# A change to a kernel

A Trainium2 kernel in raw Bass. Each change is traced through the code before it is run; then its result is given, and at the end why.

## The inputs

From the reference program:

~~~python
D_MODEL = 1024
BATCH = 1
SEQ = 1024
DEPTH = 2
A_HEADS = 8
A_HEAD_DIM = 64
A_WIDTH = A_HEADS * A_HEAD_DIM
IDX_HEADS = 8
IDX_DIM = 64
TOPK_MAX = 256
Q_BLOCK = 128
REL_BUCKETS = 32
REL_MAX_DIST = 128
B_HEADS = 4
B_KEY_DIM = 64
B_VAL_DIM = 128
B_KEY_WIDTH = B_HEADS * B_KEY_DIM
B_VAL_WIDTH = B_HEADS * B_VAL_DIM
GATE_RANK = 16
GATE_NORMALIZER = 16.0
GLA_CHUNK = 64
LRU_WIDTH = D_MODEL
LRU_BLOCKS = 4
LRU_BLOCK_DIM = LRU_WIDTH // LRU_BLOCKS
CONV_WIDTH = 4
LRU_C = 8.0
EPS = 1e-6
N_EVEN = (DEPTH + 1) // 2
N_ODD = DEPTH // 2
EVEN_SPLIT_SIZES = (
    A_WIDTH, A_WIDTH, A_WIDTH, A_WIDTH,
    IDX_HEADS * IDX_DIM, IDX_DIM, IDX_HEADS,
    B_KEY_WIDTH, B_KEY_WIDTH, B_VAL_WIDTH,
    B_VAL_WIDTH, GATE_RANK,
)
EVEN_IN = sum(EVEN_SPLIT_SIZES)
MIX_WIDTH_EVEN = A_WIDTH + B_VAL_WIDTH
kernel_name = "hybrid_dsa_gla_rglru_sandwich"
_drawn_inputs = setup_inputs
def setup_inputs(seed: int = 0) -> dict:
    key = jax.random.key(seed)
    ks = jax.random.split(key, 20)
    f32 = jnp.float32
    def nrm(k, shape, scale):
        return jax.random.normal(k, shape, f32) * scale
    u = jax.random.uniform(ks[16], (N_ODD, LRU_WIDTH), f32, 0.9, 0.999)
    a0 = u ** (1.0 / LRU_C)
    return {
        'x': nrm(ks[0], (BATCH, SEQ, D_MODEL), 1.0),
        'rel_bias': nrm(ks[1], (REL_BUCKETS, A_HEADS), 0.2),
        'pre_norm': 1.0 + nrm(ks[2], (DEPTH, D_MODEL), 0.05),
        'post_norm': 1.0 + nrm(ks[3], (DEPTH, D_MODEL), 0.05),
        'even_w_in': nrm(ks[4], (N_EVEN, D_MODEL, EVEN_IN), D_MODEL ** -0.5),
        'even_gate_w2': nrm(ks[5], (N_EVEN, GATE_RANK, B_KEY_WIDTH), GATE_RANK ** -0.5),
        'even_gate_b2': nrm(ks[6], (N_EVEN, B_KEY_WIDTH), 0.1),
        'even_w_out': nrm(ks[7], (N_EVEN, MIX_WIDTH_EVEN, D_MODEL), MIX_WIDTH_EVEN ** -0.5),
        'odd_w_in': nrm(ks[8], (N_ODD, D_MODEL, 2 * LRU_WIDTH), D_MODEL ** -0.5),
        'odd_conv_w': nrm(ks[9], (N_ODD, CONV_WIDTH, LRU_WIDTH), CONV_WIDTH ** -0.5),
        'odd_conv_b': nrm(ks[10], (N_ODD, LRU_WIDTH), 0.02),
        'odd_w_a': nrm(ks[11], (N_ODD, LRU_BLOCKS, LRU_BLOCK_DIM, LRU_BLOCK_DIM), LRU_BLOCK_DIM ** -0.5),
        'odd_b_a': nrm(ks[12], (N_ODD, LRU_WIDTH), 0.02),
        'odd_w_x': nrm(ks[13], (N_ODD, LRU_BLOCKS, LRU_BLOCK_DIM, LRU_BLOCK_DIM), LRU_BLOCK_DIM ** -0.5),
        'odd_b_x': nrm(ks[14], (N_ODD, LRU_WIDTH), 0.02),
        'odd_lambda': jnp.log(a0) - jnp.log1p(-a0),
        'odd_w_out': nrm(ks[15], (N_ODD, LRU_WIDTH, D_MODEL), LRU_WIDTH ** -0.5),
    }
def setup_inputs(seed=0):
    import zlib
    import numpy as np
    out = dict(_drawn_inputs(seed))
    spreads = {}
    factors = {'rel_bias': 3.087, 'odd_b_a': 22.387, 'odd_b_x': 8.0}
    for name, (base, spread) in spreads.items():
        noise = np.random.default_rng([zlib.crc32(name.encode()), seed]).standard_normal(out[name].shape)
        drawn = base * np.exp(spread * noise) if base else spread * noise
        out[name] = __import__('jax').numpy.asarray(drawn.astype(out[name].dtype))
    for name, factor in factors.items():
        out[name] = (out[name] * factor).astype(out[name].dtype)
    return out
~~~

## The kernel

This version passes the check below. Parts that the changes do not touch are left out, as marked.

~~~python
from contextlib import ExitStack, contextmanager
from itertools import zip_longest
import numpy as np
import concourse.bass as bass
from concourse import mybir
F32 = mybir.dt.float32
F32R = mybir.dt.float32r
BF16 = mybir.dt.bfloat16
I32 = mybir.dt.int32
ALU = mybir.AluOpType
ACT = mybir.ActivationFunctionType
P = 128
T = 1024
D = 1024
NT = T // P
KD = D // P
HALF = 512
A_HEADS, A_DIM = 8, 64
PAIRS = A_HEADS // 2
TOPK = 256
B_HEADS, B_KEY, B_VAL = 4, 64, 128
CHUNK = 64
NCH = T // CHUNK
RANK = 16
BUCKETS, MAX_DIST = 32, 128
NEAR = 2 * P
LRU_BLOCKS = 4
EPS = 1e-6
LRU_C = 8.0
NEG = -3.0e38
AQ, AK, AV, AG = 0, 512, 1024, 1536
IQ, IK, BQ, BV, BG, BLR = 2048, 2560, 2632, 3144, 3656, 4168
IW_BLR_AT = 96
QBS = list(range(TOPK // P, NT))
GROUPS = ([2, 5, 7], [3, 4, 6])
COL = {qb: n for n, qb in enumerate(GROUPS[0] + GROUPS[1])}
BITS = 31
LOGIT_SCALE = (A_DIM ** -0.5, 1.0)
def pieces(w):
    return (1, w) if w <= HALF else (2, w // 2)
class Tally:
    def __init__(self, sem):
        self.sem, self.n = sem, 0
    def __call__(self, ins, by=1):
        ins.then_inc(self.sem, by)
        self.n = self.n + by
        return ins
@contextmanager
def rounds(eng, count, *per_round):
    bases = [t.n for t, _ in per_round]
    with eng.Fori(0, count) as i:
        for (t, step), base in zip(per_round, bases):
            t.n = base + i * step
        yield i
    for (t, step), base in zip(per_round, bases):
        t.n = base + count * step
def build(nc, x, rel_bias, pre_norm, post_norm, even_w_in, even_gate_w2, gate_b2, even_w_out,
          odd_w_in, odd_channels, odd_w_a, odd_w_x, odd_w_out, near_buckets, out):
    ctx = ExitStack()
    KB = 1024
    BASE = 16512
    R0, R1, R2, R3 = BASE, BASE + 64 * KB, BASE + 128 * KB, BASE + 168 * KB
    R4 = R3 + 39424
    def at(name, shape, dt, offset):
        return nc.alloc_sbuf_tensor_at(name, shape, dt, offset=offset)
    def dram(name, shape):
        return nc.dram_tensor(name, shape, F32).ap()
    def sem(name):
        return ctx.enter_context(nc.semaphore(name))
# ... lines 70 to 106 left out
    def score_of(qb):
        return score[:, sc_off[qb]:sc_off[qb] + (qb + 1) * P]
    def mask_of(qb):
        return score_of(qb) if qb in QBS else low_mask[:, qb * P:(2 * qb + 1) * P]
# ... lines 111 to 114 left out
    SM = R1 + 62 * KB + 256
# ... lines 116 to 190 left out
    ps = ctx.enter_context(nc.psum_tensor("ps", [P, 8, HALF], F32))
# ... lines 192 to 197 left out
    def row(a):
        return bass.AP(tensor=a.tensor, offset=a.offset, ap=[[0, P], [1, D]])
    C_AV, C_BV, C_BQK, C_AG, C_BG, C_PAIR, C_WOE, C_ODD, C_WOO = 4, 8, 12, 16, 20, 24, 32, 40, 56
    BQK_ORDER = (0, 2, 1, 3)
    def dst_slot(c):
        return c % 4 if c < C_BQK else c % 2
    N_IQ = C_AV + 1
    FIRST = [(c, hf) for hf in range(2) for c in range(N_IQ)]
    PRODUCTS = [("first", q) for q in range(2 * N_IQ)] + [("iw",)]
# ... lines 207 to 211 left out
    BY_DVE = ("first", "iw", "pair")
    def nth_product(*key):
        return PRODUCTS.index(key)
    def low_count(*key):
        return sum(k[0] in BY_DVE for k in PRODUCTS[:nth_product(*key) + 1])
    def copy_count(*key):
        return sum(k[0] not in BY_DVE for k in PRODUCTS[:nth_product(*key) + 1])
    def last_product(c):
        if c < C_AV:
            return nth_product("first", FIRST.index((c, 1)))
        if c < C_BQK:
            i, n = divmod(c - C_AV, 4)
            return nth_product(("av", "bv")[i], n // 2, NT - 1)
        if c < C_AG:
            return nth_product("bqk", BQK_ORDER[c - C_BQK], 1)
        if c < C_PAIR:
            return nth_product("g", c, 1)
        return nth_product("pair", (c - C_PAIR) // 2, 2 + c % 2)
    def before_in_slot(c):
        return c - 4 if c < C_BQK else (c - 4 if c < C_BQK + 2 else c - 2)
    def gla_at(t):
        turned = 7 * t // 4 + 1
        return turned, turned + 1, min(turned + 3, 15)
    INDEXED = []
# ... lines 236 to 276 left out
    ys_hi, ys_lo, mix2_full, post2_rms, post2_done, x2_ready = (sem(n) for n in ("ys_hi", "ys_lo", "mix2_full", "post2_rms", "post2_done", "x2_ready"))
    dve_step, act_step, pool_step, pe_step = sem("dve_step"), sem("act_step"), sem("pool_step"), sem("pe_step")
    ODD_SEQ = [(0, 0), (0, 1), (1, 0), (1, 1), (0, 2), (0, 3), (2, 0), (2, 1),
               (1, 2), (1, 3), (3, 0), (3, 1), (2, 2), (2, 3), (3, 2), (3, 3)]
    ODD_HALVES = [(0, 0), (1, 0), (0, 1), (1, 1)] + [(i, hf) for i in range(2, len(ODD_SEQ)) for hf in range(2)]
    ODD_BANK = [0, 1, 6, 7]
    W2_BANK = [2, 4, 0, 6]
    def odd_half(n, m, hf):
        return ODD_HALVES.index((ODD_SEQ.index((n, m)), hf))
    def evictions(i):
        conv = sum(ODD_SEQ[c][1] < 2 for c, hf in ODD_HALVES[:i + 1])
        return conv, i + 1 - conv
    S_BANK = [2, 4]
    IX_BANK = [2, 4, 6]
    TURN_BANK = [1, 6]
    def PAIR_BANK(p, f):
        return 7 if (p, f) == (0, 1) else 0
    def keys(qb):
        return max(NEAR, (qb + 1) * P)
    NW = PAIRS * NT
    STEPS = NW + 1
# ... lines 298 to 309 left out
    NU, NG = len(UNITS), len(TURNS)
    def nth(u):
        p, e, qb = UNITS[u]
        return p * NT + qb
    def turns_at(a):
        return [g for u in units_at[a] for g in turns_of[u]] if 0 <= a < STEPS else []
    def unit_of(n, e):
        return UNITS.index((n // NT, e, n % NT))
    def buffer_of(u):
        p, e, qb = UNITS[u]
        return (nth(u) + e) % 2 * 2 + e
# ... lines 321 to 327 left out
    def filler(a):
        return FILLERS[a] if a < len(FILLERS) else []
# ... lines 330 to 352 left out
        def load_x(t):
            sp.dma_start(xt0[:, t, :], x[0, t * P:(t + 1) * P, :]).then_inc(x_in[t], 16)
# ... lines 355 to 375 left out
        def store_gla(t):
            sp.wait_ge(gla_scaled, t + 1)
            sp.dma_start(gla_d[t * P:(t + 1) * P, :], g_st[:, t % 2, :]).then_inc(gla_out[t % 2], 16)
# ... lines 379 to 388 left out
        def load_near(p):
            for e in range(2):
                if p >= 2:
                    sp.wait_ge(near_ready, UNITS.index((p - 2, e, NT - 1)) + 1)
                sp.dma_start(near[:, p % 2 * 2 + e, :], bass.AP(tensor=bias_d.tensor, offset=(2 * p + e) * P * 3 * P + P - 1,
                                                                ap=[[3 * P - 1, P], [1, NEAR]])).then_inc(near_in[p % 2 * 2 + e], 16)
# ... lines 395 to 432 left out
        def load_gates(n):
            for g, w in enumerate((odd_w_a, odd_w_x)):
                sp.dma_start(gw_raw[:, g, :, :], w[0, n].rearrange("(k p) e -> p k e", p=P)).then_inc(gw_in, 16)
# ... lines 436 to 521 left out
        def scale_gla(t):
            pool.wait_ge(gla_norm, t + 1)
            gn = g_st[:, t % 2, :].rearrange("p (h n) -> p h n", h=B_HEADS)
            rs = grstd[:, t * B_HEADS:(t + 1) * B_HEADS].unsqueeze(2).to_broadcast([P, B_HEADS, B_VAL])
            pool.tensor_tensor(gn, gn, rs, ALU.mult).then_inc(gla_scaled, 1)
# ... lines 527 to 532 left out
        def near_bias(u):
            p, e, qb = UNITS[u]
            w = min(NEAR, (qb + 1) * P)
            pool.wait_ge(near_in[p % 2 * 2 + e], 16 * (p // 2 + 1))
            if e:
                pool.wait_ge(s_masked[0], nth(u) + 1)
            elif p:
                pool.wait_ge(s_masked[1], nth(u) - NT + 1)
            dst = mask_of(qb)[:, (qb + 1) * P - w:]
            pool.tensor_tensor(dst, nearm[:, qb, NEAR - w:NEAR], near[:, p % 2 * 2 + e, NEAR - w:NEAR], ALU.add).then_inc(near_ready, 1)
# ... lines 543 to 567 left out
        def low_gates(n):
            pool.wait_ge(gw_hi, n + 1)
            pool.tensor_tensor(gwL[:, :, :, :], gw_raw[:, :, :, :], gwH[:, :, :, :].bitcast(F32), ALU.subtract).then_inc(gw_lo, 1)
# ... lines 571 to 579 left out
    def _(act):
        def high(c):
# ... lines 582 to 603 left out
            act.activation(wH[:, dst_slot(c), :, :], raw[:, c % 2, :, :], ACT.Copy).then_inc(w_hi, 1)
        steps = Tally(act_step)
        def own(ins):
            steps(ins)
            act.wait_ge(act_step, steps.n)
        def square(t, tile, ss, junk):
            own(act.activation(junk[:, :], tile, ACT.Square, accum_out=ss[:, t:t + 1]))
        def root(t, ss, done):
            act.activation(rms[:, t:t + 1], ss[:, t:t + 1], ACT.Sqrt, bias=epst, scale=1.0 / D).then_inc(done, 1)
# ... lines 613 to 616 left out
        def norm0(t):
            act.wait_ge(x_in[t], 16)
            square(t, xt0[:, t, :], ssq, junk0)
            root(t, ssq, rms_ready)
        def high_h(t):
            act.wait_ge(h_turned, t + 1)
            b = S_BANK[t % 2]
            act.activation(hH[:, :, t * P:(t + 1) * P], ps[:, b:b + 2, :].rearrange("p b (k n) -> p (b k) n", n=P),
                           ACT.Copy).then_inc(hh_done, 1)
        def high_mixed():
            act.wait_ge(mixed_in, 32)
            act.wait_ge(mixed_pad, 2)
            act.activation(mxH[:, :, :], rawm[:, :, :], ACT.Copy).then_inc(mixed_hi, 1)
        def high_first(q):
            c, hf = FIRST[q]
            cols = slice(hf * HALF, (hf + 1) * HALF)
            act.wait_ge(proj_full, q + 1)
            if c < C_AV:
                act.wait_ge(h_ready, c + 1)
                act.activation(iqH[:, c, cols], ps[:, q % 2, :], ACT.Copy).then_inc(proj_high, 1)
            else:
                act.activation(iwblr[0:A_HEADS, cols], ps[64:64 + A_HEADS, q % 2, :], ACT.Copy)
                act.activation(iwblr[IW_BLR_AT:IW_BLR_AT + RANK, cols], ps[IW_BLR_AT:IW_BLR_AT + RANK, q % 2, :], ACT.Copy)
                act.activation(ikH[0:64, cols], ps[0:64, q % 2, :], ACT.Copy).then_inc(proj_high, 1)
# ... lines 641 to 675 left out
        def relus(qb, c):
            banks, w = pieces((qb + 1) * P)
            for e in range(2):
                n = QBS.index(qb) * A_HEADS + 2 * c + e
                act.wait_ge(sc_full, n + 1)
                if n >= 2:
                    act.wait_ge(acc_done, n - 1)
                b = IX_BANK[n % 3]
                act.activation(relu[:, n % 2, 0:banks * w].rearrange("p (b w) -> p b w", b=banks),
                               ps[:, b:b + banks, 0:w], ACT.Relu).then_inc(relu_done, 1)
        def values_out(name, s, t):
            q = nth_product(name, s, t)
            act.wait_ge(proj_full, q + 1)
            dst = v if name == "av" else bv
            act.activation(dst[:, t, s * NEAR:(s + 1) * NEAR], ps[:, q % 2, 0:NEAR], ACT.Copy).then_inc(proj_copied, 1)
# ... lines 691 to 719 left out
        def exponents(pr):
            if pr:
                act.wait_ge(decs_ready, 1)
            act.wait_ge(cum_ready, 2 * pr + 1)
            act.activation(g_a[:, :], g_c[:, :], ACT.Exp, scale=1.0 / 16).then_inc(exp_ready, 1)
            act.activation(g_b[:, :], g_c[:, :], ACT.Exp, scale=-1.0 / 16).then_inc(exp_ready, 1)
            act.wait_ge(cum_ready, 2 * pr + 2)
            act.activation(g_d[:, :], g_d[:, :], ACT.Exp, scale=-1.0 / 16).then_inc(exp_ready, 1)
# ... lines 728 to 735 left out
        def keys_out(t):
            act.wait_ge(kn_full, t + 1)
            if t >= 2:
                act.wait_ge(u_full, 2 * (t - 1))
            act.activation(kn[:, t % 2, :, :], ps[:, 2, 0:2 * P].rearrange("p (a n) -> p a n", a=2), ACT.Copy).then_inc(kn_ready, 1)
        def gla_result(u):
# ... lines 742 to 752 left out
            act.wait_ge(o_out, u + 1)
            four = slice(u * B_HEADS, (u + 1) * B_HEADS)
            act.activation(grms[:, four], gssq[:, four], ACT.Sqrt, bias=epst, scale=1.0 / B_VAL).then_inc(gla_root, 1)
        for i in range(16):
# ... lines 757 to 770 left out
        def split_pair(p, f):
            hf, j = divmod(f, 2)
            act.wait_ge(proj_full, nth_product("pair", p, f) + 1)
            if p >= 2:
                act.wait_ge(s_full[1], NT * (p - 1))
            act.activation(qkH[p % 2][:, j, hf * HALF:(hf + 1) * HALF], ps[:, PAIR_BANK(p, f), :], ACT.Copy,
                           scale=LOGIT_SCALE[j]).then_inc(proj_high, 1)
        def exponent(u):
            p, e, qb = UNITS[u]
            i, w = buffer_of(u), (qb + 1) * P
            act.wait_ge(max_ready[e], nth(u) + 1)
            act.activation(prob[:, i, 0:w], prob[:, i, 0:w], ACT.Exp, bias=nmx[:, i:i + 1],
                           accum_out=lsum[:, i:i + 1]).then_inc(exp_done[e], 1)
        def copy_turned(g):
            m = TURNS[g][2]
            act.wait_ge(turn_full, g + 1)
            if g < 2:
                for t in range(2):
                    act.wait_ge(gla_out[t], 8 * NT)
            else:
                act.wait_ge(pv_done, g - 1)
            act.activation(pT[:, g % 2, 0:m * P], ps[:, TURN_BANK[g % 2], 0:m * P], ACT.Copy).then_inc(turn_out, 1)
# ... lines 793 to 824 left out
        def split_mix(t):
            if t >= 2:
                act.wait_ge(mix_full, t - 1)
            act.activation(msH[:, t % 2, :, :], mixT[:, :, t * P:(t + 1) * P], ACT.Copy).then_inc(ms_hi, 1)
# ... lines 829 to 847 left out
        def xr_of(n, j, hf):
            i = odd_half(n, j, hf)
            act.wait_ge(odd_full, i + 1)
            if n and hf == 0:
                act.wait_ge(conv_done, 2 * (n - 1) + j + 1)
            act.activation(xr[:, j, 3 + hf * HALF:3 + (hf + 1) * HALF], ps[:, ODD_BANK[i % 4], :], ACT.Copy).then_inc(xr_ready, 1)
        def xch_of(n, j):
            if n:
                act.wait_ge(gate_full, 4 * n)
            act.wait_ge(conv_done, 2 * n + j + 1)
            act.activation(xcH[:, j, :], xc[:, j, :], ACT.Copy).then_inc(xch_done, 1)
        def gate_weights(n):
            act.wait_ge(gw_in, 32 * n + 32)
            if n:
                act.wait_ge(gate_full, 4 * n)
            act.activation(gwH[:, :, :, :], gw_raw[:, :, :, :], ACT.Copy).then_inc(gw_hi, 1)
        def silu_of(n, j):
            if n:
                act.wait_ge(y_done, 2 * (n - 1) + j + 1)
            for hf in range(2):
                i = odd_half(n, 2 + j, hf)
                act.wait_ge(odd_full, i + 1)
                act.activation(silu_g[:, j, hf * HALF:(hf + 1) * HALF], ps[:, ODD_BANK[i % 4], :], ACT.Sigmoid).then_inc(sgg_done, 1)
        def sigmoids(n):
            if n:
                act.wait_ge(y_done, 2 * n)
            for j in range(2):
                for g, dst, bias in ((0, t_r, bias_a), (1, t_i, bias_x)):
                    act.wait_ge(gate_full, 4 * n + 2 * j + g + 1)
                    b = S_BANK[g]
                    act.activation(dst[:, j, :].rearrange("p (b w) -> p b w", b=2), ps[:, b:b + 2, :], ACT.Sigmoid,
                                   bias=bias[:, 2 * n + j:2 * n + j + 1]).then_inc(gate_sig, 1)
        def decays(n):
            act.wait_ge(gate_sig, 4 * n + 4)
            for j in range(2):
                J = 2 * n + j
                act.activation(t_a[:, j, :], t_r[:, j, :], ACT.Exp, scale=lam_n[:, J:J + 1])
                act.activation(y[:, J, :], t_r[:, j, :], ACT.Tanh, scale=lam_p[:, J:J + 1]).then_inc(tanh_done, 1)
        def roots(n):
            for j in range(2):
                act.wait_ge(ratio_done, 2 * n + j + 1)
                act.activation(t_r[:, j, :], y[:, 2 * n + j, :], ACT.Sqrt).then_inc(mult_done, 1)
        def split_y(k):
            if k < 2:
                act.wait_ge(conv_done, 2 * LRU_BLOCKS)
            elif k >= 6:
                act.wait_ge(input_gated, 2 * LRU_BLOCKS)
            act.wait_ge(y_done, k + 1)
            act.activation(ysH[k][:, :], y[:, k, :], ACT.Copy).then_inc(ys_hi, 1)
        act.wait_ge(lam_3, 1)
        high(C_ODD + 2)
        for j in range(2):
            xr_of(0, j, 0)
        gate_weights(0)
        for j in range(2):
            xr_of(0, j, 1)
            high(C_ODD + 3 + j)
        for j in range(2):
            xch_of(0, j)
        for n in range(LRU_BLOCKS):
            if n + 1 < LRU_BLOCKS:
                for j in range(2):
                    for hf in range(2):
                        xr_of(n + 1, j, hf)
                    high(C_ODD + ODD_SEQ.index((n + 1, j)) + 3)
            sigmoids(n)
            if n + 1 < LRU_BLOCKS:
                gate_weights(n + 1)
            decays(n)
            if n + 1 < LRU_BLOCKS:
                silu_of(n, 0)
                high(C_ODD + ODD_SEQ.index((n, 2)) + 3)
                for j in range(2):
                    xch_of(n + 1, j)
                roots(n)
                silu_of(n, 1)
                if n + 2 < LRU_BLOCKS:
                    high(C_ODD + ODD_SEQ.index((n, 3)) + 3)
        n = LRU_BLOCKS - 1
        for k in range(2):
            high(C_WOO + k)
            split_y(k)
        split_y(2)
        silu_of(n, 0)
        split_y(3)
        roots(n)
        high(C_WOO + 2)
        split_y(4)
        split_y(5)
        silu_of(n, 1)
        high(C_WOO + 3)
        split_y(6)
        high(C_WOO + 4)
        split_y(7)
        for k in range(5, KD):
            high(C_WOO + k)
        for t in range(NT):
            b = W2_BANK[t % 4]
            act.wait_ge(mix2_full, t + 1)
            own(act.activation(junk3[:, :].rearrange("p (b w) -> p b w", b=2), ps[:, b:b + 2, :], ACT.Square, accum_out=ssq[:, t:t + 1]))
            root(t, ssq, post2_rms)
    @block.vector
    def _(dve):
        steps = Tally(dve_step)
        def own(ins):
            steps(ins)
            dve.wait_ge(dve_step, steps.n)
        def scale_x(t):
            dve.wait_ge(rms_ready, t + 1)
            own(dve.reciprocal(rstd[:, t:t + 1], rms[:, t:t + 1]))
            if t >= 2:
                dve.wait_ge(h_turned, t - 1)
            dve.scalar_tensor_tensor(hn0[:, t % 2, :], xt0[:, t, :], rstd[:, t:t + 1], wpre0[:, :],
                                     ALU.mult, ALU.mult).then_inc(h_ready, 1)
        def low_h(t):
            dve.wait_ge(hh_done, t + 1)
            b = S_BANK[t % 2]
            toks = slice(t * P, (t + 1) * P)
            dve.tensor_tensor(hL[:, :, toks], ps[:, b:b + 2, :].rearrange("p b (k n) -> p (b k) n", n=P),
                              hH[:, :, toks].bitcast(F32), ALU.subtract).then_inc(hl_done, 1)
        def low_first(q):
            c, hf = FIRST[q]
            cols = slice(hf * HALF, (hf + 1) * HALF)
            dve.wait_ge(proj_high, q + 1)
            if c < C_AV:
                dve.wait_ge(h_ready, c + 5)
                dve.tensor_tensor(iqL[:, c, cols], ps[:, q % 2, :], iqH[:, c, cols].bitcast(F32), ALU.subtract).then_inc(proj_free, 1)
            else:
                dve.tensor_tensor(ikL[0:64, cols], ps[0:64, q % 2, :], ikH[0:64, cols].bitcast(F32), ALU.subtract).then_inc(proj_free, 1)
        dve.wait_ge(small_in, 16)
        for t in range(NT):
            scale_x(t)
            if t == 7:
                low_first(0)
            if t:
                low_h(t - 1)
        low_first(1)
        low_h(7)
        for q in range(2, 2 * N_IQ):
            low_first(q)
        dve.wait_ge(proj_full, nth_product("iw") + 1)
        dve.tensor_scalar(wq[:, :, :].rearrange("p t h -> p (t h)"), ps[:, nth_product("iw") % 2, 0:NT * A_HEADS], float(np.float32(8 ** -0.5)), A_DIM ** -0.5,
                          ALU.mult, ALU.mult).then_inc(proj_free, 1)
        dve.wait_ge(proj_free, low_count("iw"))
        n = 0
        for qb in QBS:
            w = (qb + 1) * P
            for h in range(A_HEADS):
                dve.wait_ge(relu_done, n + 1)
                if h == 0:
                    dve.tensor_scalar(score_of(qb), relu[:, n % 2, 0:w], wq[:, qb, h:h + 1], None, ALU.mult).then_inc(acc_done, 1)
                else:
                    dve.wait_ge(acc_done, n)
                    dve.scalar_tensor_tensor(score_of(qb), relu[:, n % 2, 0:w], wq[:, qb, h:h + 1], score_of(qb),
                                             ALU.mult, ALU.add).then_inc(acc_done, 1)
                n += 1
        dve.wait_ge(diag_done, len(QBS))
        cand_f = cand[:, :].bitcast(F32)
        def count(qb, threshold, op, dst):
            j = COL[qb]
            return steps(dve.tensor_scalar(junk1[:, j % 3, 0:(qb + 1) * P], score_of(qb), threshold, None, op, ALU.add,
                                           accum_out=dst[:, j:j + 1]))
        def settle(g, i):
            cols = slice(3 * g, 3 * g + 3)
            own(dve.tensor_scalar(rej[:, cols], cnt[:, cols], float(TOPK), float(1 << (BITS - 1 - i)), ALU.is_lt, ALU.mult))
            if i < BITS - 1:
                own(dve.scalar_tensor_tensor(cand[:, cols], cand[:, cols], 1 << (BITS - 2 - i), rej[:, cols],
                                             ALU.bitwise_xor, ALU.bitwise_xor))
            else:
                own(dve.tensor_tensor(cand[:, cols], cand[:, cols], rej[:, cols], ALU.bitwise_xor))
        def gates_summed(pr):
            dve.wait_ge(ln_ready, pr + 1)
            g_l, g_n = ((g_a, g_b), (kdec[:, 1, :], g_b1))[pr]
            own(dve.scalar_tensor_tensor(g_l[:, :], g_l[:, :], 0.0, g_n[:, :], ALU.min, ALU.subtract))
            dve.tensor_tensor_scan(g_c[:, :], reset[:, :], g_l[:, :], 0.0, ALU.mult, ALU.add).then_inc(cum_ready, 1)
            dve.wait_ge(cum_ready, 2 * pr + 1)
            gc = g_c[:, :].rearrange("p (c n) -> p c n", n=CHUNK)
            last = gc[:, :, CHUNK - 1:CHUNK].to_broadcast([P, NCH, CHUNK])
            dve.tensor_tensor(g_d[:, :].rearrange("p (c n) -> p c n", n=CHUNK), gc, last, ALU.subtract).then_inc(cum_ready, 1)
        def keys_decayed(pr):
            dve.wait_ge(exp_ready, 3 * pr + 1)
            dve.wait_ge(proj_copied, copy_count("bqk", 2 + pr, 1))
            dve.tensor_copy(decay[:, pr, :], g_a[:, CHUNK - 1:T:CHUNK])
            dve.scalar_tensor_tensor(bqk[:, pr, :], bqk[:, pr, :], B_KEY ** -0.5, g_a[:, :], ALU.mult, ALU.mult)
            dve.wait_ge(exp_ready, 3 * pr + 2)
            dve.tensor_tensor(kdec[:, pr, :], bqk[:, 2 + pr, :], g_b[:, :], ALU.mult)
            dve.wait_ge(exp_ready, 3 * pr + 3)
            dve.tensor_tensor(bqk[:, 2 + pr, :], bqk[:, 2 + pr, :], g_d[:, :], ALU.mult).then_inc(decs_ready, 1)
        def norm_of(t):
            dve.wait_ge(gla_root, t + 1)
            four = slice(t * B_HEADS, (t + 1) * B_HEADS)
            dve.reciprocal(grstd[:, four], grms[:, four]).then_inc(gla_norm, 1)
        def gla_step(t):
            dve.wait_ge(gla_const, 4)
            dve.wait_ge(att_full, t + 1)
            if t >= 2:
                dve.wait_ge(o_full, t - 1)
            dve.copy_predicated(att[:, t % 2, :, :], tri[:, :].unsqueeze(1).to_broadcast([P, B_HEADS, P]),
                                ps[:, 3, :].rearrange("p (h n) -> p h n", h=B_HEADS)).then_inc(att_ready, 1)
            for c in (2 * t, 2 * t + 1):
                if c == NCH - 1:
                    break
                dve.wait_ge(u_full, c + 1)
                if c:
                    dve.wait_ge(st_ready, c)
                if c >= 3:
                    dve.wait_ge(o_full, (c - 3) // 2 + 1)
                for pr in range(2):
                    for e in range(2):
                        rows = slice(64 * e, 64 * e + 64)
                        ins = dve.scalar_tensor_tensor(state[rows, (c + 1) % 4, pr, :], state[rows, c % 4, pr, :],
                                                       decay[rows, pr, c:c + 1],
                                                       ps[rows, 6 + c % 2, pr * 2 * B_VAL + e * B_VAL:pr * 2 * B_VAL + (e + 1) * B_VAL],
                                                       ALU.mult, ALU.add)
                ins.then_inc(st_ready, 1)
        def beside(n):
            if n == 24:
                dve.wait_ge(gla_const, 1)
                gates_summed(0)
            if n == 28:
                keys_decayed(0)
                gates_summed(1)
            if n == 32:
                keys_decayed(1)
            for t in range(NT):
                if n == 34 + 3 * t:
                    gla_step(t)
                if n == 39 + 3 * t:
                    norm_of(t)
        for g in range(2):
            for qb in GROUPS[g]:
                count(qb, 0.0, ALU.is_ge, cnt)
            dve.wait_ge(dve_step, steps.n)
        own(dve.tensor_scalar(rej[:, :], cnt[:, :], float(TOPK), -1.0, ALU.is_lt, ALU.mult))
        own(dve.tensor_scalar(cand[:, :], rej[:, :], 1 << 30, None, ALU.bitwise_xor))
        for g in range(2):
            for qb in GROUPS[g]:
                count(qb, cand_f[:, COL[qb]:COL[qb] + 1], ALU.is_ge, cnt)
            dve.wait_ge(dve_step, steps.n)
        for i in range(BITS - 1):
            for g in range(2):
                settle(g, i)
                for qb in GROUPS[g]:
                    count(qb, cand_f[:, COL[qb]:COL[qb] + 1], ALU.is_ge, cnt)
                beside(2 * i + g)
        for n in range(2 * (BITS - 1), 2 * BITS):
            beside(n)
        for g in range(2):
            settle(g, BITS - 1)
        for g in range(2):
            for qb in GROUPS[g]:
                count(qb, cand_f[:, COL[qb]:COL[qb] + 1], ALU.is_gt, cnt)
            dve.wait_ge(dve_step, steps.n)
        own(dve.tensor_scalar(need[:, :], cnt[:, :], -1.0, float(TOPK), ALU.mult, ALU.add))
        def make_mask(qb):
            w, j = (qb + 1) * P, COL[qb]
            th = cand_f[:, j:j + 1]
            own(dve.tensor_scalar(eqt[:, 0:w], score_of(qb), th, None, ALU.is_equal))
            own(dve.tensor_tensor_scan(rank[:, 0:w], onet.to_broadcast([P, w]), eqt[:, 0:w], 0.0, ALU.mult, ALU.add))
            own(dve.scalar_tensor_tensor(rank[:, 0:w], rank[:, 0:w], need[:, j:j + 1], eqt[:, 0:w], ALU.is_le, ALU.mult))
            own(dve.scalar_tensor_tensor(rank[:, 0:w], score_of(qb), th, rank[:, 0:w], ALU.is_gt, ALU.add))
            dve.tensor_scalar(mask_of(qb), rank[:, 0:w], -1.0, -NEG, ALU.add, ALU.mult).then_inc(mask_ready, 1)
            dve.wait_ge(mask_ready, QBS.index(qb) + 1)
        def odd_decay():
            dve.wait_ge(lam_1, 1)
            own(dve.tensor_scalar(lam_p, lam_e, 2.0, None, ALU.add))
            own(dve.reciprocal(lam_p, lam_p))
            own(dve.tensor_tensor(lam_e, lam_e, lam_p, ALU.mult))
            own(dve.tensor_tensor(lam_z, lam_e, lam_e, ALU.mult))
            own(dve.tensor_scalar(lam_p, lam_z, 1.0 / 17, 1.0 / 15, ALU.mult, ALU.add))
            for d in (13, 11, 9, 7, 5, 3, 1):
                own(dve.tensor_tensor(lam_p, lam_p, lam_z, ALU.mult))
                own(dve.tensor_scalar(lam_p, lam_p, 1.0 / d, None, ALU.add))
            own(dve.scalar_tensor_tensor(lam_p, lam_p, 2.0, lam_e, ALU.mult, ALU.mult))
            own(dve.tensor_scalar(lam_n, lam, -1.0, 0.0, ALU.mult, ALU.max))
            own(dve.tensor_tensor(lam_p, lam_p, lam_n, ALU.add))
            own(dve.tensor_scalar(lam_n, lam_p, -LRU_C, None, ALU.mult))
            dve.tensor_scalar(lam_p, lam_p, LRU_C, None, ALU.mult).then_inc(lam_3, 1)
        def low_pair_result(p, f):
            hf, j = divmod(f, 2)
            cols = slice(hf * HALF, (hf + 1) * HALF)
            dve.wait_ge(proj_high, 2 * N_IQ + 4 * p + f + 1)
            dve.scalar_tensor_tensor(qkL[p % 2][:, j, cols], ps[:, PAIR_BANK(p, f), :], LOGIT_SCALE[j], qkH[p % 2][:, j, cols].bitcast(F32),
                                     ALU.mult, ALU.subtract).then_inc(proj_free, 1)
        def masked(u):
            p, e, qb = UNITS[u]
            i, w = buffer_of(u), (qb + 1) * P
            banks, wb = pieces(w)
            b = S_BANK[e]
            dve.wait_ge(s_full[e], nth(u) + 1)
            dve.wait_ge(near_ready, u + 1)
            if nth(u) >= 2:
                dve.wait_ge(turn_full, turns_of[unit_of(nth(u) - 2, e)][-1] + 1)
            dve.tensor_tensor_reduce(out=prob[:, i, 0:w].rearrange("p (b w) -> p b w", b=banks),
                                     in0=ps[:, b:b + banks, 0:wb],
                                     in1=mask_of(qb).rearrange("p (b w) -> p b w", b=banks),
                                     scale=1.0, scalar=NEG, op0=ALU.add, op1=ALU.max,
                                     accum_out=mx[:, i:i + 1]).then_inc(s_masked[e], 1)
            dve.wait_ge(s_masked[e], nth(u) + 1)
            dve.tensor_scalar(nmx[:, i:i + 1], mx[:, i:i + 1], -1.0, None, ALU.mult).then_inc(max_ready[e], 1)
        def inverse(u):
            e, i = UNITS[u][1], buffer_of(u)
            dve.wait_ge(exp_done[e], nth(u) + 1)
            own(dve.reciprocal(rl[:, i:i + 1], lsum[:, i:i + 1]))
        def attended(u):
            p, e, qb = UNITS[u]
            i = buffer_of(u)
            dve.wait_ge(pv_done, turns_of[u][-1] + 1)
            cols = slice((2 * p + e) * A_DIM, (2 * p + e + 1) * A_DIM)
            dve.tensor_scalar(a_nat[:, qb, cols], ps[:, 7, e * A_DIM:(e + 1) * A_DIM],
                              rl[:, i:i + 1], None, ALU.mult).then_inc(out_done, 1)
        for f in range(2):
            low_pair_result(0, f)
        for a in range(STEPS + 2):
            n0, n1 = a, a - 1
            if a == 1:
                for hf in range(2):
                    dve.wait_ge(gate_out[hf], 16 * KD)
            if n0 < NW:
                masked(unit_of(n0, 0))
            for p, f in ended:
                if ended[p, f] == a - 1:
                    low_pair_result(p, f)
            if 0 <= n0 - 1 < NW:
                inverse(unit_of(n0 - 1, 0))
            if 0 <= n1 - 2 < NW:
                attended(unit_of(n1 - 2, 1))
            if 0 <= n1 < NW:
                masked(unit_of(n1, 1))
            if 0 <= n1 - 1 < NW:
                inverse(unit_of(n1 - 1, 1))
            if 0 <= n0 - 1 < NW:
                attended(unit_of(n0 - 1, 0))
            if a + 2 < NT:
                make_mask(a + 2)
            if a == 26:
                odd_decay()
        for k in range(KD):
            dve.wait_ge(mixT_full, k + 1)
            dve.wait_ge(silu_done, k + 1)
            b = S_BANK[k % 2]
            dve.tensor_tensor(mixT[:, k, :].rearrange("p (b w) -> p b w", b=2), ps[:, b:b + 2, :],
                              sg[:, k % 2, :].rearrange("p (b w) -> p b w", b=2), ALU.mult).then_inc(mix_done, 1)
        dve.wait_ge(row_in, 32)
        def after(t, b, weight, full_rms, xt, tmp, x_in_sems, posts, xs, wait_out=None):
            dve.wait_ge(full_rms, t + 1)
            own(dve.reciprocal(rstd[:, t:t + 1], rms[:, t:t + 1]))
            if wait_out is not None:
                wait_out()
            dve.scalar_tensor_tensor(tmp[:, t % 2, :].rearrange("p (b w) -> p b w", b=2), ps[:, b:b + 2, :], rstd[:, t:t + 1],
                                     weight[:, :].rearrange("p (b w) -> p b w", b=2), ALU.mult, ALU.mult).then_inc(posts, 1)
            dve.wait_ge(posts, t + 1)
            dve.wait_ge(x_in_sems[t % 2], 16 * (t // 2 + 1))
            dst = xt if wait_out is None else tmp
            dve.tensor_tensor(dst[:, t % 2, :], xt[:, t % 2, :], tmp[:, t % 2, :], ALU.add).then_inc(xs, 1)
        for t in range(NT + 1):
            if t < NT:
                after(t, S_BANK[t % 2], wpost, post_rms, xt1, tmp1, x1_in, post_done, x1_ready)
                dve.wait_ge(rms1_ready, t + 1)
                own(dve.reciprocal(rstd[:, t:t + 1], rms[:, t:t + 1]))
                if t >= 2:
                    dve.wait_ge(h1_turned, t - 1)
                dve.scalar_tensor_tensor(hn1[:, t % 2, :], xt1[:, t % 2, :], rstd[:, t:t + 1], wpre1[:, :],
                                         ALU.mult, ALU.mult).then_inc(h1_ready, 1)
            if t:
                u = t - 1
                dve.wait_ge(h1h_done, u + 1)
                toks = slice(u * P, (u + 1) * P)
                for i in range(2):
                    ins = dve.tensor_tensor(h1L[i][:, :, toks], ps[:, 6 + i, :].rearrange("p (k n) -> p k n", n=P),
                                            h1H[:, 4 * i:4 * i + 4, toks].bitcast(F32), ALU.subtract)
                ins.then_inc(h1l_done, 1)
        dve.wait_ge(mix_full, NT)
        dve.memset(xr[:, :, 0:3], 0.0).then_inc(xr_pad, 1)
        def convolve(n, j):
            J = 2 * n + j
            if n:
                dve.wait_ge(input_gated, 2 * (n - 1) + j + 1)
            dve.wait_ge(xr_pad, 1)
            dve.wait_ge(xr_ready, evictions(odd_half(n, j, 1))[0])
            own(dve.tensor_scalar(xc[:, j, :], xr[:, j, 0:T], conv_w[:, J:J + 1, 0], conv_b[:, J:J + 1], ALU.mult, ALU.add))
            for i in range(1, 4):
                ins = dve.scalar_tensor_tensor(xc[:, j, :], xr[:, j, i:i + T], conv_w[:, J:J + 1, i], xc[:, j, :], ALU.mult, ALU.add)
                if i < 3:
# ... lines 1232 to 1234 left out
        def low_conv(n, j):
            dve.wait_ge(xch_done, 2 * n + j + 1)
            dve.tensor_tensor(xcL[:, j, :], xc[:, j, :], xcH[:, j, :].bitcast(F32), ALU.subtract).then_inc(xcl_done, 1)
        def gate_input(n, j):
            dve.wait_ge(gate_sig, 4 * n + 2 * j + 2)
            dve.tensor_tensor(t_i[:, j, :], t_i[:, j, :], xc[:, j, :], ALU.mult).then_inc(input_gated, 1)
        def ratio(n, j):
            dve.wait_ge(tanh_done, 2 * n + j + 1)
            own(dve.tensor_tensor(t_r[:, j, :], t_a[:, j, :], t_a[:, j, :], ALU.mult))
            dve.scalar_tensor_tensor(y[:, 2 * n + j, :], t_r[:, j, :], 1.0, y[:, 2 * n + j, :], ALU.add, ALU.mult).then_inc(ratio_done, 1)
        def silu_half(n, j, hf):
            i = odd_half(n, 2 + j, hf)
            cols = slice(hf * HALF, (hf + 1) * HALF)
            dve.wait_ge(sgg_done, evictions(i)[1])
            dve.tensor_tensor(silu_g[:, j, cols], ps[:, ODD_BANK[i % 4], :], silu_g[:, j, cols], ALU.mult).then_inc(silu_g_done, 1)
        def recur(n, j):
            dve.wait_ge(mult_done, 2 * n + j + 1)
            dve.wait_ge(input_gated, 2 * n + j + 1)
            own(dve.tensor_tensor(t_i[:, j, :], t_i[:, j, :], t_r[:, j, :], ALU.mult))
            own(dve.tensor_tensor_scan(y[:, 2 * n + j, :], t_a[:, j, :], t_i[:, j, :], 0.0, ALU.mult, ALU.add))
        def gated(n, j):
            dve.wait_ge(silu_g_done, 4 * n + 2 * j + 2)
            dve.tensor_tensor(y[:, 2 * n + j, :], y[:, 2 * n + j, :], silu_g[:, j, :], ALU.mult).then_inc(y_done, 1)
        def low_y(k):
            dve.wait_ge(ys_hi, k + 1)
            dve.tensor_tensor(ysL[k][:, :], y[:, k, :], ysH[k][:, :].bitcast(F32), ALU.subtract).then_inc(ys_lo, 1)
# ... lines 1261 to 1303 left out
            def stored():
                if t >= 2:
                    dve.wait_ge(o2_out[t % 2], 16 * (t // 2))
            after(t, W2_BANK[t % 4], wpost2, post2_rms, xt2, tmp2, x2_in, post2_done, x2_ready, stored)
    @block.tensor
    def _(pe):
        steps = Tally(pe_step)
        def own(ins):
            steps(ins)
            pe.wait_ge(pe_step, steps.n)
        def three(dst, lhs, rhs, k, nk):
            (lH, lL), (rH, rL) = lhs, rhs
            pe.matmul(dst, lH, rH, start=k == 0, stop=False)
            pe.matmul(dst, lH, rL, start=False, stop=False)
            return pe.matmul(dst, lL, rH, start=False, stop=k == nk - 1)
        def weights_first(bank, weights, hf, xs=(lambda k: hH[:, k, :], lambda k: hL[:, k, :]), ks=range(KD)):
            cols = slice(hf * HALF, (hf + 1) * HALF)
            for k in ks:
                last = three(ps[:, bank, :], [w[:, k, :] for w in weights], [h(k)[:, cols] for h in xs], k, KD)
            return last
        def bank_free(q):
            key = PRODUCTS[q - 2]
            if key[0] in BY_DVE:
                pe.wait_ge(proj_free, low_count(*key))
            else:
                pe.wait_ge(proj_copied, copy_count(*key))
        def column_half(c, q, hf):
            s = dst_slot(c)
            pe.wait_ge(w_lo, c + 1)
            bank_free(q)
            weights_first(q % 2, (wH[:, s], wL[:, s]), hf).then_inc(proj_full, 1)
        def token_tile(name, i, t):
            c = {"av": C_AV, "bv": C_BV}[name] + 2 * i
            slot, q = dst_slot(c), nth_product(name, i, t)
            pe.wait_ge(w_lo, c + 2)
            bank_free(q)
            toks = slice(t * P, (t + 1) * P)
            for k in range(KD):
                last = three(ps[:, q % 2, 0:NEAR], (hH[:, k, toks], hL[:, k, toks]),
                             (wH[:, slot:slot + 2, k, :], wL[:, slot:slot + 2, k, :]), k, KD)
            last.then_inc(proj_full, 1)
# ... lines 1345 to 1347 left out
        def turn_h(t, src, first_bank, full):
            for k in range(KD):
                last = pe.transpose(ps[:, first_bank + k // 4, k % 4 * P:(k % 4 + 1) * P], src[:, t % 2, k * P:(k + 1) * P], ident[:, :])
            last.then_inc(full, 1)
        def turn_x(t):
            pe.wait_ge(h_ready, t + 1)
            if t >= 2:
                pe.wait_ge(hl_done, t - 1)
            turn_h(t, hn0, S_BANK[t % 2], h_turned)
        def first_chunk(q):
            c, hf = FIRST[q]
            if c < C_AV:
                pe.wait_ge(w_lo, c + 1)
            else:
                pe.wait_ge(mixed_lo, 1)
            pe.wait_ge(hl_done, 4 * hf + 4)
            if q >= 2:
                pe.wait_ge(proj_free, q - 1)
            weights_first(q % 2, (wH[:, c], wL[:, c]) if c < C_AV else (mxH, mxL), hf).then_inc(proj_full, 1)
# ... lines 1367 to 1380 left out
        def head_product(e, b, w, q, k):
            rows = slice(64 * e, 64 * e + 64)
            (qh, ql), (kh, kl) = [t[rows] for t in q], [t[rows] for t in k]
            banks, wb = pieces(w)
            for i in range(banks):
                cols = slice(i * wb, (i + 1) * wb)
                yield pe.matmul(ps[:, b + i, 0:wb], qh, kh[:, cols], start=True, stop=False)
                yield pe.matmul(ps[:, b + i, 0:wb], qh, kl[:, cols], start=False, stop=False)
                yield pe.matmul(ps[:, b + i, 0:wb], ql, kh[:, cols], start=False, stop=True)
        def side_by_side(products):
            last = [None, None]
            for pair in zip_longest(*products):
                for e, ins in enumerate(pair):
                    if ins is not None:
                        last[e] = ins
            return last
        def head_scores(qb, c):
            toks = slice(qb * P, (qb + 1) * P)
            n = QBS.index(qb) * A_HEADS + 2 * c
            if n >= 2:
                pe.wait_ge(relu_done, n - 1)
            both = side_by_side([head_product(e, IX_BANK[(n + e) % 3], (qb + 1) * P, (iqH[:, c, toks], iqL[:, c, toks]), (ikH, ikL))
                                 for e in range(2)])
            for ins in both:
                ins.then_inc(sc_full, 1)
# ... lines 1406 to 1410 left out
        for name, i in (("av", 1), ("bv", 0), ("bv", 1)):
            if name == "bv" and i == 0:
                pe.wait_ge(acc_done, len(QBS) * A_HEADS)
            for t in range(NT):
                token_tile(name, i, t)
        rank_rows = slice(IW_BLR_AT, IW_BLR_AT + RANK)
        pe.wait_ge(w2_in, 64)
        for pr in range(2):
# ... lines 1419 to 1426 left out
        def gla_turn(t):
            toks = slice(t * P, (t + 1) * P)
            if t == 0:
                pe.wait_ge(decs_ready, 2)
# ... lines 1431 to 1439 left out
            for h in (0, 2, 1, 3):
                rows = slice(h % 2 * 64, h % 2 * 64 + 64)
                last = pe.matmul(ps[:, 3, h * P:(h + 1) * P], kdec[rows, h // 2, toks], bqk[rows, h // 2, toks],
                                 start=True, stop=True)
# ... lines 1444 to 1446 left out
        def gla_update(t):
            pe.wait_ge(kn_ready, t + 1)
            for cc in range(2):
                c = 2 * t + cc
                if c >= 2:
                    pe.wait_ge(st_ready, c - 1)
                rows = slice(cc * CHUNK, (cc + 1) * CHUNK)
                for pr in range(2):
                    last = pe.matmul(ps[:, 6 + cc, pr * NEAR:(pr + 1) * NEAR], kn[rows, t % 2, pr, :],
                                     bv[rows, t, pr * NEAR:(pr + 1) * NEAR], start=True, stop=True)
                last.then_inc(u_full, 1)
        def gla_output(u):
# ... lines 1459 to 1462 left out
            for h in (0, 2, 1, 3):
                cols = slice(h * B_VAL, (h + 1) * B_VAL)
                rows = slice(h % 2 * 64, h % 2 * 64 + 64)
                for cc in range(2):
                    c = 2 * u + cc
                    out_rows = slice(cc * CHUNK, (cc + 1) * CHUNK)
                    pe.matmul(ps[out_rows, 4 + u % 2, cols],
                              bqk[rows, h // 2, c * CHUNK:(c + 1) * CHUNK], state[rows, c % 4, h // 2, :],
# ... lines 1471 to 1495 left out
        def head_logits(a):
            products = [iter(()), iter(())]
            for u in units_at[a]:
                p, e, qb = UNITS[u]
                pe.wait_ge(proj_free, low_count("pair", p, 1 if qb < NT // 2 else 3))
                if nth(u):
                    pe.wait_ge(s_masked[e], nth(u))
                toks = slice(qb * P, (qb + 1) * P)
                h, l = qkH[p % 2], qkL[p % 2]
                products[e] = head_product(e, S_BANK[e], keys(qb), (h[:, 0, toks], l[:, 0, toks]), (h[:, 1, :], l[:, 1, :]))
# ... lines 1506 to 1508 left out
        def turn(g):
            u, first, m = TURNS[g]
            p, e, qb = UNITS[u]
            if first == 0:
                pe.wait_ge(exp_done[e], nth(u) + 1)
            if g >= 2:
                pe.wait_ge(turn_out, g - 1)
            for i in range(m):
                last = pe.transpose(ps[:, TURN_BANK[g % 2], i * P:(i + 1) * P],
                                    prob[:, buffer_of(u), (first + i) * P:(first + i + 1) * P], ident[:, :])
            last.then_inc(turn_full, 1)
        def weigh(g):
            u, first, m = TURNS[g]
            p, e, qb = UNITS[u]
            pe.wait_ge(turn_out, g + 1)
            if first == 0 and u:
                pe.wait_ge(out_done, u)
            for i in range(m):
                kb = first + i
                last = pe.matmul(ps[:, 7, 0:P], pT[:, g % 2, i * P:(i + 1) * P], v[:, kb, p * P:(p + 1) * P],
                                 start=kb == 0, stop=kb == qb)
            last.then_inc(pv_done, 1)
# ... lines 1531 to 1560 left out
        def out_tile(t, s, mh, ml, woh, wol, lo_done, freed, full):
            pe.wait_ge(lo_done, t + 1)
            if freed is not None:
                pe.wait_ge(freed, t - 1)
            for hf in range(2):
                cols = slice(hf * HALF, (hf + 1) * HALF)
                for k in range(KD):
                    last = three(ps[:, S_BANK[s] + hf, :], (mh[:, s, k, :], ml[:, s, k, :]), (woh[:, k, cols], wol[:, k, cols]), k, KD)
            last.then_inc(full, 1)
        def turn_h1(t, s):
            pe.wait_ge(h1_ready, t + 1)
            if not (isinstance(t, int) and t == 0):
                pe.wait_ge(h1l_done, t)
            for k in range(KD):
                last = pe.transpose(ps[:, 6 + k // 4, k % 4 * P:(k % 4 + 1) * P], hn1[:, s, k * P:(k + 1) * P], ident[:, :])
            last.then_inc(h1_turned, 1)
# ... lines 1577 to 1584 left out
        def odd_chunk(i):
            c, hf = ODD_HALVES[i]
            if hf == 0:
                pe.wait_ge(w_lo, C_ODD + c + 1)
            if i >= 4:
                conv, gates = evictions(i - 4)
                if ODD_SEQ[ODD_HALVES[i - 4][0]][1] < 2:
                    pe.wait_ge(xr_ready, conv)
                else:
                    pe.wait_ge(silu_g_done, gates)
            weights_first(ODD_BANK[i % 4], (w_slot_H[c % 3], w_slot_L[c % 3]), hf,
                          xs=(lambda k: h1H[:, k, :], lambda k: h1L[k // 4][:, k % 4, :])).then_inc(odd_full, 1)
        def block_gates(n):
            pe.wait_ge(xcl_done, 2 * n + 2)
            pe.wait_ge(gw_lo, n + 1)
            for j in range(2):
                for g in range(2):
                    if 4 * n + 2 * j >= 2:
                        pe.wait_ge(gate_sig, 4 * n + 2 * j + g - 1)
                    for hf in range(2):
                        cols = slice(hf * HALF, (hf + 1) * HALF)
                        for k in range(2):
                            last = three(ps[:, S_BANK[g] + hf, :],
# ... lines 1608 to 1623 left out
        def final_part(t, k):
            toks = slice(t * P, (t + 1) * P)
            for hf in range(2):
                cols = slice(hf * HALF, (hf + 1) * HALF)
                last = three(ps[:, W2_BANK[t % 4] + hf, :], (ysH[k][:, toks], ysL[k][:, toks]), (w2oH[k][:, cols], w2oL[k][:, cols]), k, KD)
            return last
# ... lines 1630 to 1645 left out
_WHOLE = ["x", "rel_bias", "pre_norm", "post_norm", "even_w_in", "even_gate_w2", "even_w_out", "odd_w_in",
          "odd_w_a", "odd_w_x", "odd_w_out"]
def laid_out(inputs):
    arrays = {name: np.ascontiguousarray(inputs[name]) for name in _WHOLE}
    def columns(a):
        a = np.asarray(a)
        return np.moveaxis(a.reshape(*a.shape[:-1], -1, P), (-1, -2), (0, 1)).reshape(P, -1)
    arrays["odd_channels"] = np.ascontiguousarray(np.concatenate(
        [columns(inputs[n][0]) for n in ("odd_conv_w", "odd_conv_b", "odd_b_a", "odd_b_x", "odd_lambda")], axis=1))
    arrays["gate_b2"] = np.ascontiguousarray(columns(inputs["even_gate_b2"][0]))
    arrays["near_buckets"] = near_bucket_table()
    return arrays
# ... lines 1658 to 1670 left out
def kernel(**inputs):
# ... lines 1672 to 1676 left out
    for name, a in arrays.items():
        feeds[f"in_{name}"] = a
        args[name] = nc.dram_tensor(f"in_{name}", a.shape, mybir.dt.from_np(a.dtype), kind="ExternalInput").ap()
    args["out"] = nc.dram_tensor("out_0", (1, T, D), F32, kind="ExternalOutput").ap()
# ... lines 1681 to 1684 left out
~~~

## The check

Each version is built for the chip and then run in the instruction-level simulator with its race detector on. The run must end, and the outputs must be finite and agree with the reference within bounds. A version can fail by a data race, a semaphore race, a deadlock, NaN or inf, wrong values, a read of memory that it has not written, or a refusal by the build. The simulator fills memory that was never written with NaN and refuses most reads of bytes that still belong to an earlier tile. The race detector takes semaphore waits and drains, with what follows from them, as order. Queue order serves between TensorE's matmuls and transposes, except in the row-tile case below; on another engine it does not order a compute instruction's write after an earlier compute instruction's read, whatever the distance. It also counts as data races, when nothing orders them, two engines on one PSUM bank and 32-partition quadrant, reads included; two matmuls from different row tiles of one tiling mode into one bank and quadrant; and two Pool instructions in which different Q7 cores both read or both write the same 16 partitions, the cores being counted from each operand's start partition. A wait on an engine's compute instruction covers its earlier compute instructions. Most reads of SBUF or PSUM bytes last written under another tensor's name are refused, padding included.

## Change 1, to the kernel above

~~~diff
--- before.py
+++ after.py
@@ -1007,8 +1007,9 @@
             j = COL[qb]
             return steps(dve.tensor_scalar(junk1[:, j % 3, 0:(qb + 1) * P], score_of(qb), threshold, None, op, ALU.add,
                                            accum_out=dst[:, j:j + 1]))
-        def settle(g, i):
-            cols = slice(3 * g, 3 * g + 3)
+        def settle(i):
+            cols = slice(0, 6)
+            dve.wait_ge(dve_step, steps.n)
             own(dve.tensor_scalar(rej[:, cols], cnt[:, cols], float(TOPK), float(1 << (BITS - 1 - i)), ALU.is_lt, ALU.mult))
             if i < BITS - 1:
                 own(dve.scalar_tensor_tensor(cand[:, cols], cand[:, cols], 1 << (BITS - 2 - i), rej[:, cols],
@@ -1085,15 +1086,14 @@
                 count(qb, cand_f[:, COL[qb]:COL[qb] + 1], ALU.is_ge, cnt)
             dve.wait_ge(dve_step, steps.n)
         for i in range(BITS - 1):
+            settle(i)
             for g in range(2):
-                settle(g, i)
                 for qb in GROUPS[g]:
                     count(qb, cand_f[:, COL[qb]:COL[qb] + 1], ALU.is_ge, cnt)
                 beside(2 * i + g)
         for n in range(2 * (BITS - 1), 2 * BITS):
             beside(n)
-        for g in range(2):
-            settle(g, BITS - 1)
+        settle(BITS - 1)
         for g in range(2):
             for qb in GROUPS[g]:
                 count(qb, cand_f[:, COL[qb]:COL[qb] + 1], ALU.is_gt, cnt)
~~~

### Trace

1. The diff, in order.
 - Hunk 1: `settle(g, i)` becomes `settle(i)`. `cols` changes from `slice(3*g, 3*g+3)` to `slice(0, 6)`, and `dve.wait_ge(dve_step, steps.n)` is added at its head. Touched: `rej`, `cnt`, `cand` columns 0..5 and semaphore `dve_step`.
 - Hunk 2: in `for i in range(BITS - 1)`, one `settle(i)` stands before the two group passes in place of one before each. After the loop, one `settle(BITS - 1)` replaces two calls.

2. Are six columns the right width? `GROUPS` is `([2,5,7],[3,4,6])`, and `COL` maps these to 0..5. The slices 0:3 and 3:6 together were 0:6, and earlier lines use `rej[:, :]`, `cnt[:, :]` and `cand[:, :]` against six counted columns. The access stays inside the tensors.

3. Do the bit values per column stay the same? Before the loop, `cand` is set to `1 << 30` xor `rej`, then both groups are counted at that candidate.
 - Old i=0: settle(0,0) uses 2^30 for rejection and sets 2^29, then group 0 is counted; group 1 likewise.
 - New i=0: all six columns are settled with 2^30 and 2^29, then both groups are counted.
 - Middle i=15: reject 2^15, set 2^14. Last in loop, i=29: reject 2^1, set 2^0.
 - After the loop, settle(30) rejects `1 << 0` and takes the `else` branch.
 Each column sees the same sequence, so values agree provided each read sees its count.

4. Does `settle(i)` read a finished `cnt`? In this check a same-engine read-after-write on VectorE needs a wait or an explicit drain; the Trainium skill's VectorE page states that the DRAIN after each op does not make it safe. `count` returns `steps(...)`, so each count increments `dve_step` and advances `steps.n`. The new `dve.wait_ge(dve_step, steps.n)` covers all six counts issued before it. In the old order, group 0's counts were covered by the `own` waits inside the other group's settle; those now vanish, but the new head wait replaces them. At i=0 the pre-loop wait already stands, so the added one is met at once.

5. Is `cand` finished before the counts read it? The second op of `settle` goes through `own`, which waits for `steps.n`. Both groups' counts follow that wait. `rej` is likewise waited on between its write and its read. For write-after-read, the next settle's write of `cand` follows the head wait, which covers the previous six counts' threshold reads.

6. Does `junk1[:, j % 3, ...]` collide? Group 0 uses j=0,1,2, giving slots 0,1,2; group 1 uses j=3,4,5, giving slots 0,1,2 again. In the old loop, `settle(1, i)` stood between the groups, with `own` waits covering group 0's counts. In the new loop, group 0's three counts are followed by `beside(2*i)` and then group 1's counts, with no settle between.
 At i=0, `beside(0)` matches none of 24, 28, 32, or 34+3t, 39+3t (t=0..7), so it emits nothing. Count qb=2 writes slot 0 columns 0:384; count qb=3 writes slot 0 columns 0:512, three instructions later. Both are writes by the same engine to the same bytes, a write after a write.

7. Does queue order cover that write after write? The check states that on an engine other than TensorE, queue order does not order a write after an earlier read; it says that queue order serves between TensorE's matmuls and transposes, except in the row-tile case. The accesses here are write and write. `junk1` is never read as an operand in the printed lines. Does passing code contain an unwaited same-engine write pair? In the first passes, `dve.wait_ge(dve_step, steps.n)` stands after each group, so group 1's slot reuse always follows a wait. The three-slot rotation, matched to groups of three, places each slot once between waits. The passing code therefore never leaves a pair of `junk1` writes without a wait.

8. Does another wait intervene? `count` has only `steps(...)`, an increment without a wait. Inside group 1 no wait precedes the first count. Waits inside `beside` appear only from n=24 on, so i=0 through i=11 lack any between the groups. The VectorE page says a next op does not start until the pipe empties, but calls this a start gap rather than a visibility fence. No semaphore orders the count of qb=3 after the count of qb=2; the same holds for qb=5 and 4 in slot 1, and for 7 and 6 in slot 2.

9. Other places. `beside` uses its own semaphores and `own`; its work keeps the same n and order. `dve_step` has a single incrementing engine, so counts and targets remain consistent and the wait is always reachable. The final passes keep their trailing waits. No buffer is added.

10. Weighing. Values and semaphore counts hold. The unordered pair of writes to `junk1` slots 0 to 2 between the groups is met at i=0 on every schedule, with overlapping bytes 0:384 in slot 0. The forecast is a data race on `junk1`.

Verdict before the run: it fails with a data race (chance of passing: 15 in 100).

### Result

The version failed with a data race.

~~~text
RaceCondition: Single-core race (core 0)
WRITE(junk1_92) without proper synchronization with prior op WRITE(junk1_92) which is DVE instruction #100, but this WRITE is only synchronized with DVE instructions through #99.
Prior Instruction I-2693 : DVE TensorScalarPtr wait:S[dve_step]>=24 out=[dt.bfloat16@junk1_92_set:[[3072, 128], [1, 384]], dt.float32@cnt_88_set:[[6, 128], [1, 1]]] in=[dt.float32@score_78_set:[[4224, 128], [1, 384]], dt.float32@cand_86_set:[[6, 128], [1, 1]]] op0=AluOpType.is_ge reverse0=False op1=AluOpType.add reverse1=False apply_transpose=False is_tensor_scalar_addr=False is_scalar_tensor_tensor=False is_tensor_tensor_scan=False negate_second_output=False  update:S[dve_step]++1
Current Instruction I-2696 : DVE TensorScalarPtr out=[dt.bfloat16@junk1_92_set:[[3072, 128], [1, 512]], dt.float32@cnt_88_set+3:[[6, 128], [1, 1]]] in=[dt.float32@score_78_set+384:[[4224, 128], [1, 512]], dt.float32@cand_86_set+3:[[6, 128], [1, 1]]] op0=AluOpType.is_ge reverse0=False op1=AluOpType.add reverse1=False apply_transpose=False is_tensor_scalar_addr=False is_scalar_tensor_tensor=False is_tensor_tensor_scan=False negate_second_output=False  update:S[dve_step]++1
~~~

## Trying a fix

Step 8 of the trace found this fault: I-2693 is the count of `qb=2` (`cnt` column 0, 384 columns) and I-2696 that of `qb=3` (column 3, 512 columns), both in `junk1` slot 0 at `i=0`. Group 1 needs a wait on group 0's counts.

~~~diff
--- before.py
+++ after.py
@@ -1089,4 +1089,6 @@
             settle(i)
             for g in range(2):
+                if g:
+                    dve.wait_ge(dve_step, steps.n)
                 for qb in GROUPS[g]:
                     count(qb, cand_f[:, COL[qb]:COL[qb] + 1], ALU.is_ge, cnt)
~~~

At `i=0` group 0 raises `dve_step` from 24 to 27, and the new wait asks for 27 before group 1 reuses the three `junk1` slots. The merged `settle(i)` stays, with its head wait ordering the next group 0. Every target is a count already issued, so no deadlock arises. The remaining risk is an order in `beside` that rested on the removed settles; its printed lines carry their own waits. Chance of passing: 94 in 100.

The patched version passed the check.

The run confirms that a wait between the groups suffices; it ran in the simulator, not on a chip. The patch cures the fault and keeps the merged `settle(i)`. It orders a little more than needed: group 1's first count waits for all three group 0 counts, though it shares a slot with only the first. The passes over both groups outside the loop, two before it and one after, already end in waits. The try's "Every target is a count already issued" is not exact: at `i=12` and `i=14` the last increment before the new wait comes from the `own` in `gates_summed`, which `beside(24)` and `beside(28)` call. That instruction too is issued before the wait, so the absence of a deadlock stands.

## Why change 1 failed

The message supplies the rule: a VectorE write that overlaps an earlier one needs a wait or an explicit drain that covers it, and queue order does not serve. Before the change, the `own` waits of `settle(1, i)` gave that order.

On a chip, likely no harm (not run): the Trainium skill's PSUM page calls VectorE's queue strict FIFO, no printed line reads `junk1`, the counts go to separate `cnt` columns, and `settle` waits for them.

The trace in hindsight. The forecast was right. Steps 6 and 8 decided it, and step 8's range i=0 to i=11 holds, since `beside(24)` comes at i=12. Step 10's "overlapping bytes 0:384" is wrong in its unit: the message prints `junk1` as bfloat16, so these are 384 elements, or 768 bytes, per partition.

Step 7 overstates: "never leaves a pair of `junk1` writes without a wait". The three counts of one group do run unwaited, into slots 0, 1 and 2; only writes to the same slot were always separated by a wait. The result settles the question step 7 left open.

The patched version passed, so no second fault lay behind the first.

To carry over. When a change removes or moves a step that waited between two groups of VectorE instructions, check each rotating scratch slot for reuse across the groups, even when the scratch is only written and its values are never read.
